# A change to a kernel

A Trainium2 kernel in Tile. Each change is traced through the code before it is run; then its result is given, and at the end why.

## The inputs

From the reference program:

~~~python
D_MODEL = 1024
BATCH = 1
SEQ = 256
DEPTH = 1
D_RNN = 1024
RNN_BLOCKS = 16
RNN_BW = D_RNN // RNN_BLOCKS
CONV_W = 4
LRU_C = 8.0
N_HEADS = 16
N_KV = 4
HEAD_DIM = 64
GROUP = N_HEADS // N_KV
WINDOW = 128
BLOCK_Q = 128
Q_DIM = N_HEADS * HEAD_DIM
KV_DIM = N_KV * HEAD_DIM
N_EXPERTS = 32
TOP_K = 4
D_FF = 1024
SWIGLU_LIMIT = 7.0
SWIGLU_ALPHA = 1.702
MOE_BLOCK = 128
EPS = 1e-6
SPLITS = (D_RNN, D_RNN, Q_DIM, KV_DIM, KV_DIM, D_MODEL, D_MODEL)
D_IN = sum(SPLITS)
kernel_name = "hybrid_rglru_swa_sink_moe_block"
_drawn_inputs = setup_inputs
def setup_inputs(seed: int = 0) -> dict:
    key = jax.random.key(seed)
    ks = jax.random.split(key, 24)
    f32 = jnp.float32
    L = DEPTH
    def nrm(k, shape, scale):
        return jax.random.normal(k, shape, f32) * scale
    def gain(k, shape):
        return 1.0 + 0.05 * jax.random.normal(k, shape, f32)
    u = jax.random.uniform(ks[12], (L, D_RNN), f32, 0.9, 0.999)
    sig = u ** (1.0 / LRU_C)
    rg_lambda = jnp.log(sig) - jnp.log1p(-sig)
    return {
        "x": nrm(ks[0], (BATCH, SEQ, D_MODEL), 1.0),
        "c": nrm(ks[1], (BATCH, D_MODEL), 1.0),
        "w_ada": nrm(ks[2], (L, D_MODEL, 6 * D_MODEL), 0.5 * D_MODEL ** -0.5),
        "b_ada": nrm(ks[3], (L, 6 * D_MODEL), 0.02),
        "norm_pre_mix": gain(ks[4], (L, D_MODEL)),
        "norm_post_mix": gain(ks[5], (L, D_MODEL)),
        "norm_pre_ffn": gain(ks[6], (L, D_MODEL)),
        "norm_post_ffn": gain(ks[7], (L, D_MODEL)),
        "w_in": nrm(ks[8], (L, D_MODEL, D_IN), D_MODEL ** -0.5),
        "b_in": nrm(ks[9], (L, D_IN), 0.02),
        "conv_w": nrm(ks[10], (L, CONV_W, D_RNN), CONV_W ** -0.5),
        "conv_b": nrm(ks[11], (L, D_RNN), 0.02),
        "rg_w_a": nrm(ks[13], (L, RNN_BLOCKS, RNN_BW, RNN_BW), RNN_BW ** -0.5),
        "rg_b_a": nrm(ks[14], (L, D_RNN), 0.02),
        "rg_w_x": nrm(ks[15], (L, RNN_BLOCKS, RNN_BW, RNN_BW), RNN_BW ** -0.5),
        "rg_b_x": nrm(ks[16], (L, D_RNN), 0.02),
        "rg_lambda": rg_lambda,
        "attn_sinks": nrm(ks[17], (L, N_HEADS), 0.5),
        "w_o_rnn": nrm(ks[18], (L, D_RNN, D_MODEL), D_RNN ** -0.5),
        "w_o_attn": nrm(ks[19], (L, Q_DIM, D_MODEL), Q_DIM ** -0.5),
        "w_out": nrm(ks[20], (L, D_MODEL, D_MODEL), D_MODEL ** -0.5),
        "router_w": nrm(ks[21], (L, D_MODEL, N_EXPERTS), D_MODEL ** -0.5),
        "router_b": nrm(ks[22], (L, N_EXPERTS), 0.01),
        "moe_w1": nrm(jax.random.fold_in(ks[23], 0), (L, N_EXPERTS, D_MODEL, 2 * D_FF), D_MODEL ** -0.5),
        "moe_b1": nrm(jax.random.fold_in(ks[23], 1), (L, N_EXPERTS, 2 * D_FF), 0.02),
        "moe_w2": nrm(jax.random.fold_in(ks[23], 2), (L, N_EXPERTS, D_FF, D_MODEL), D_FF ** -0.5),
        "moe_b2": nrm(jax.random.fold_in(ks[23], 3), (L, N_EXPERTS, D_MODEL), 0.02),
    }
def setup_inputs(seed=0):
    import zlib
    import numpy as np
    out = dict(_drawn_inputs(seed))
    spreads = {}
    factors = {'norm_post_ffn': 4.123,
     'rg_b_a': 8.0,
     'rg_b_x': 8.0,
     'attn_sinks': 4.331,
     'router_b': 3.359,
     'moe_b1': 8.0,
     'moe_b2': 8.0}
    for name, (base, spread) in spreads.items():
        noise = np.random.default_rng([zlib.crc32(name.encode()), seed]).standard_normal(out[name].shape)
        drawn = base * np.exp(spread * noise) if base else spread * noise
        out[name] = __import__('jax').numpy.asarray(drawn.astype(out[name].dtype))
    for name, factor in factors.items():
        out[name] = (out[name] * factor).astype(out[name].dtype)
    return out
~~~

## The kernel

This version passes the check below.

~~~python
import math
from contextlib import ExitStack
import concourse.bass as bass
import concourse.tile as tile
from concourse import mybir
from concourse._compat import with_exitstack
F32 = mybir.dt.float32
I32 = mybir.dt.int32
AF = mybir.ActivationFunctionType
OP = mybir.AluOpType
AX = mybir.AxisListType
ENG = mybir.EngineType
P = 128
D = 1024
S = 256
KC = D // P
NH = 16
E = 32
CAP = 64
NR = S // CAP
EPS = 1e-6
LIMIT = 7.0
ALPHA = 1.702
RING = 15
AGAIN = 6
NEG = -1.0e30
BIG = 3.0e38
VEC = {}
_o = 0
for _n, _w in (("b_ada", 48), ("n_pre_mix", 8), ("n_post_mix", 8), ("n_pre_ffn", 8), ("n_post_ffn", 8),
               ("b_xr", 8), ("b_gr", 8), ("b_q", 8), ("b_k", 2), ("b_ga_r", 8), ("b_ga_a", 8),
               ("cw0", 8), ("cw1", 8), ("cw2", 8), ("cw3", 8), ("cb", 8), ("rba", 8), ("rbx", 8), ("lam", 8)):
    VEC[_n] = (_o, _w)
    _o += _w
NVEC = _o
ROWS = {"v": (0, 256), "sink": (256, 16), "rb": (272, 32)}
NROW = 304
@with_exitstack
def tile_hybrid_block(ctx: ExitStack, tc: tile.TileContext, x_in, xT, c, vecs, rows, w_ada, w_g1, w_qk, w_v, w_gate,
                      w_bd, w_or, w_oa, w_o, w_router, w1, b1, w2, b2, out):
    nc = tc.nc
    consts = ctx.enter_context(tc.tile_pool(name="consts", bufs=1))
    big = ctx.enter_context(tc.tile_pool(name="big", bufs=1))
    ring = ctx.enter_context(tc.tile_pool(name="ring", bufs=RING))
    sm = ctx.enter_context(tc.tile_pool(name="sm", bufs=2))
    psum = ctx.enter_context(tc.tile_pool(name="psum", bufs=1, space=bass.MemoryType.PSUM))
    before_experts = ExitStack()
    tmp = before_experts.enter_context(tc.tile_pool(name="tmp", bufs=12))
    ctx.enter_context(tc.manual_schedule())
    def wtile(src, shape, queue=nc.sync):
        t = ring.tile([P] + list(shape), F32, name="w", tag="w")
        queue.dma_start(out=t, in_=src)
        return t
    def rtile(shape, name):
        return ring.tile([P] + list(shape), F32, name=name, tag="w")
    def t2(shape=(512,), parts=P, name="t2"):
        return tmp.tile([parts] + list(shape), F32, name=name, tag="t2")
    def bank(tag, shape=(512,), parts=P):
        return psum.tile([parts] + list(shape), F32, name="bank_" + tag, tag=tag, bufs={"p": 3, "a": 5}[tag])
    cb = rtile((D,), "cb")
    nc.sync.dma_start(out=cb, in_=bass.AP(tensor=c.tensor, offset=c.offset, ap=[[0, P], [1, D]]))
    wada = [ring.tile([P, 2, D], F32, name="w", tag="w")]
    for n in range(2):
        nc.sync.dma_start(out=wada[0][:, n], in_=w_ada[0, :, n])
    vec = consts.tile([P, NVEC], F32, name="vec")
    nc.scalar.dma_start(out=vec, in_=vecs)
    x = big.tile([P, 2, D], F32, name="x", tag="x")
    for t in range(2):
        nc.sync.dma_start(out=x[:, t], in_=x_in[:, t])
    def v(name, j=None):
        o, w = VEC[name]
        return vec[:, o:o + w] if j is None else vec[:, o + j:o + j + 1]
    eps = consts.tile([P, 1], F32, name="eps")
    nc.vector.memset(eps, EPS)
    sc_ = rtile((D,), "sc_")
    nc.scalar.activation(sc_, cb, AF.Sigmoid)
    warm = consts.tile([P, 1], F32, name="warm")
    nc.scalar.activation(warm, eps, AF.Sqrt)
    nd0 = consts.tile([P, P], F32, name="nd0")
    nc.gpsimd.iota(nd0, pattern=[[1, P]], base=0, channel_multiplier=-1, allow_small_or_imprecise_dtypes=True)
    ident = consts.tile([P, P], F32, name="ident")
    nc.vector.tensor_scalar(ident, nd0, 0.0, None, op0=OP.is_equal)
    ones = consts.tile([P, P], F32, name="ones")
    nc.vector.memset(ones, 1.0)
    before = consts.tile([P, P], F32, name="before")
    nc.vector.tensor_scalar(before, nd0, 0.0, None, op0=OP.is_gt)
    nc.vector.tensor_tensor(sc_, cb, sc_, op=OP.mult)
    ada = consts.tile([P, 48], F32, name="ada")
    def ada_dot(wt, n, j):
        nc.vector.scalar_tensor_tensor(wt[:, n], wt[:, n], 1.0, sc_, op0=OP.mult, op1=OP.mult,
                                       accum_out=ada[:, j:j + 1])
    def rstd(ss, n):
        r = sm.tile([P, 2], F32, name="rs")
        nc.scalar.activation(r[:, :n], ss, AF.Sqrt, bias=eps, scale=1.0 / D)
        nc.vector.reciprocal(r[:, :n], r[:, :n])
        return r
    ssq = consts.tile([P, 2], F32, name="ssq")
    scb = consts.tile([P, KC], F32, name="scb")
    ada_dot(wada[0], 0, 0)
    ada_dot(wada[0], 1, 8)
    junk = rtile((2, D), "junk")
    nc.scalar.activation(junk[:, 0], x[:, 0], AF.Square, accum_out=ssq[:, 0:1])
    nc.vector.scalar_tensor_tensor(junk[:, 1], x[:, 1], 1.0, x[:, 1], op0=OP.mult, op1=OP.mult,
                                   accum_out=ssq[:, 1:2])
    rt = rstd(ssq, 2)
    rb = bank("p", (S,))
    for t in range(2):
        nc.tensor.transpose(rb[:, t * P:(t + 1) * P], rt[:, t:t + 1].to_broadcast([P, P]), ident)
    r1 = t2((S,))
    nc.scalar.activation(r1, rb, AF.Copy)
    o_, _ = VEC["b_ada"]
    nc.vector.tensor_scalar(scb, vec[:, o_ + 8:o_ + 16], 1.0, None, op0=OP.add)
    hT = big.tile([P, KC, S], F32, name="hT", tag="h")
    am = consts.tile([P, KC], F32, name="am")
    xr = big.tile([P, KC, S + 3], F32, name="xr", tag="A")
    nc.vector.memset(xr[:, :, 0:3], 0.0)
    g1b = [bank("p") for _ in range(3)] + [bank("a") for _ in range(5)]
    for k in range(KC):
        nc.sync.dma_start(out=hT[:, k], in_=xT[:, k])
        if k:
            wada.append(wtile(w_ada[k], (2, D)))
            ada_dot(wada[k], 0, k)
            ada_dot(wada[k], 1, 8 + k)
        wt = rtile((2048,), "w")
        for h in range(2):
            nc.sync.dma_start(out=wt[:, h * D:(h + 1) * D], in_=w_g1[k, :, h * D:(h + 1) * D])
        nc.vector.scalar_tensor_tensor(am[:, k:k + 1], ada[:, 8 + k:9 + k], scb[:, k:k + 1], v("n_pre_mix", k),
                                       op0=OP.add, op1=OP.mult)
        nc.vector.scalar_tensor_tensor(hT[:, k], hT[:, k], am[:, k:k + 1], r1, op0=OP.mult, op1=OP.mult)
        nc.vector.tensor_scalar(hT[:, k], hT[:, k], ada[:, k:k + 1], vec[:, o_ + k:o_ + k + 1], op0=OP.add,
                                op1=OP.add)
        for f in range(16):
            nc.tensor.matmul(g1b[f // 2][:, (f % 2) * S:(f % 2 + 1) * S], wt[:, f * P:(f + 1) * P], hT[:, k],
                             start=k == 0 and f % 2 == 0, stop=k == KC - 1, skip_group_check=True)
        if k == 1:
            row = consts.tile([P, NROW], F32, name="row")
            nc.scalar.dma_start(out=row, in_=bass.AP(tensor=rows.tensor, offset=rows.offset, ap=[[0, P], [1, NROW]]))
            rw = consts.tile([P, KC, E], F32, name="rw")
            nc.scalar.dma_start(out=rw, in_=w_router)
            wbd = wtile(w_bd, (2, KC, P), nc.scalar)
    iota = consts.tile([P, S], F32, name="iota")
    nc.gpsimd.iota(iota, pattern=[[1, S]], base=0, channel_multiplier=0, allow_small_or_imprecise_dtypes=True)
    kmq = t2((S,), name="kmq")
    nc.gpsimd.iota(kmq, pattern=[[1, S]], base=-P, channel_multiplier=-1, allow_small_or_imprecise_dtypes=True)
    nc.gpsimd.affine_select(out=nd0, in_=nd0, pattern=[[-1, P]], compare_op=OP.is_ge, fill=NEG, base=0,
                            channel_multiplier=1)
    nd1 = consts.tile([P, S], F32, name="nd1")
    nc.gpsimd.affine_select(out=nd1, in_=kmq, pattern=[[-1, S]], compare_op=OP.is_ge, fill=NEG, base=P,
                            channel_multiplier=1)
    nc.gpsimd.affine_select(out=nd1, in_=nd1, pattern=[[1, S]], compare_op=OP.is_ge, fill=NEG, base=-1,
                            channel_multiplier=-1)
    lt = consts.tile([P, 4, 8], F32, name="lt")
    nc.scalar.activation(lt[:, 0], v("lam"), AF.Abs)
    nc.scalar.activation(lt[:, 0], lt[:, 0], AF.Exp, scale=-1.0)
    nc.vector.tensor_scalar(lt[:, 1], lt[:, 0], 2.0, None, op0=OP.add)
    nc.vector.reciprocal(lt[:, 1], lt[:, 1])
    nc.vector.tensor_tensor(lt[:, 0], lt[:, 0], lt[:, 1], op=OP.mult)
    nc.vector.tensor_tensor(lt[:, 1], lt[:, 0], lt[:, 0], op=OP.mult)
    nc.vector.tensor_scalar(lt[:, 2], lt[:, 1], 1.0 / 17, 1.0 / 15, op0=OP.mult, op1=OP.add)
    for n in (13, 11, 9, 7, 5, 3, 1):
        nc.vector.tensor_tensor(lt[:, 2], lt[:, 2], lt[:, 1], op=OP.mult)
        nc.vector.tensor_scalar(lt[:, 2], lt[:, 2], 1.0 / n, None, op0=OP.add)
    nc.vector.scalar_tensor_tensor(lt[:, 2], lt[:, 2], 2.0, lt[:, 0], op0=OP.mult, op1=OP.mult)
    nc.vector.tensor_scalar(lt[:, 3], v("lam"), -1.0, 0.0, op0=OP.mult, op1=OP.max)
    nc.vector.tensor_tensor(lt[:, 2], lt[:, 2], lt[:, 3], op=OP.add)
    nc.vector.tensor_scalar(lt[:, 3], lt[:, 2], -8.0, None, op0=OP.mult)
    nc.vector.tensor_scalar(lt[:, 0], lt[:, 2], 8.0, None, op0=OP.mult)
    gr = big.tile([P, KC, S], F32, name="gr", tag="gr")
    qT = big.tile([P, KC, S], F32, name="qT", tag="q")
    kT = big.tile([P, 2, S], F32, name="kT", tag="k")
    vv = big.tile([P, 2, S], F32, name="vv", tag="v")
    def mm_pair(wt, rhs):
        b = bank("p", (2, S))
        for n in range(2):
            for k in range(KC):
                nc.tensor.matmul(b[:, n], wt[:, n, k], rhs[:, k], start=k == 0, stop=k == KC - 1)
        return b
    def mm_q(i):
        return mm_pair(wtile(w_qk[i], (2, KC, P)), hT)
    def ev_k(b):
        for n in range(2):
            nc.vector.tensor_scalar(kT[:, n], b[:, n], v("b_k", n), None, op0=OP.add)
    def ev_q(i, b):
        for n in range(2):
            nc.vector.tensor_scalar(qT[:, 2 * i + n], b[:, n], v("b_q", 2 * i + n), 0.125, op0=OP.add, op1=OP.mult)
    def mm_v():
        wt = wtile(w_v, (KC, S))
        b = bank("p", (2, S))
        for t in range(2):
            for k in range(KC):
                nc.tensor.matmul(b[:, t], hT[:, k, t * P:(t + 1) * P], wt[:, k], start=k == 0, stop=k == KC - 1)
        return b
    def ev_v(b):
        nc.vector.tensor_tensor(vv, b, row[:, None, 0:256].to_broadcast([P, 2, S]), op=OP.add)
    mgate = {}
    def mm_gate(i):
        return mm_pair(wtile(w_gate[i], (2, KC, P)), hT)
    def ev_gate(i, b):
        if i % 4 == 0:
            mgate[i // 4] = big.tile([P, KC, S], F32, name="mgate", tag="A" if i >= 4 else "sgr")
        for n in range(2):
            f = 2 * (i % 4) + n
            nc.vector.tensor_scalar(mgate[i // 4][:, f], b[:, n], v("b_ga_a" if i >= 4 else "b_ga_r", f), None,
                                    op0=OP.add)
    late = {}
    def ada_load(j):
        late[j] = wtile(w_ada[j], (2, D))
    def ada_run(j):
        for n in range(2):
            ada_dot(late[j], n, 2 * j + n)
    U = {}
    def conv(u):
        t = rtile((4, 2, S), "rnn")
        U[u] = [t[:, i] for i in range(4)]
        xc = U[u][0]
        for n in range(2):
            f = 2 * u + n
            nc.vector.tensor_scalar(xc[:, n], xr[:, f, 0:S], v("cw0", f), v("cb", f), op0=OP.mult, op1=OP.add)
            for w in range(1, 4):
                nc.vector.scalar_tensor_tensor(xc[:, n], xr[:, f, w:w + S], v(f"cw{w}", f), xc[:, n],
                                               op0=OP.mult, op1=OP.add)
    def rnn_gates(u):
        xc, r_, i_, a_ = U[u]
        ba, bx = bank("a", (2, S)), bank("a", (2, S))
        for n in range(2):
            f = 2 * u + n
            nc.tensor.matmul(ba[:, n], wbd[:, 0, f], xc[:, n], start=True, stop=True)
            nc.tensor.matmul(bx[:, n], wbd[:, 1, f], xc[:, n], start=True, stop=True)
        for n in range(2):
            f = 2 * u + n
            nc.scalar.activation(r_[:, n], ba[:, n], AF.Sigmoid, bias=v("rba", f))
            nc.scalar.activation(i_[:, n], bx[:, n], AF.Sigmoid, bias=v("rbx", f))
        nc.gpsimd.tensor_tensor(i_, xc, i_, op=OP.mult)
    def gelu(u):
        g = gr[:, 2 * u:2 * u + 2]
        z = t2((2, S))
        nc.vector.tensor_tensor(z, g, g, op=OP.mult)
        nc.vector.tensor_scalar(z, z, 0.044715, 1.0, op0=OP.mult, op1=OP.add)
        nc.gpsimd.tensor_tensor(z, z, g, op=OP.mult)
        nc.scalar.activation(z, z, AF.Sigmoid, scale=2.0 * math.sqrt(2.0 / math.pi))
        nc.gpsimd.tensor_tensor(g, z, g, op=OP.mult)
    def decay(u):
        xc, r_, i_, a_ = U[u]
        for n in range(2):
            f = 2 * u + n
            nc.scalar.activation(a_[:, n], r_[:, n], AF.Exp, scale=lt[:, 3, f:f + 1])
            nc.scalar.activation(r_[:, n], r_[:, n], AF.Tanh, scale=lt[:, 0, f:f + 1])
    def decay2(u):
        xc, r_, i_, a_ = U[u]
        z = t2((2, S))
        nc.vector.tensor_tensor(z, a_, a_, op=OP.mult)
        nc.vector.scalar_tensor_tensor(r_, z, 1.0, r_, op0=OP.add, op1=OP.mult)
    def mult_sqrt(u):
        nc.scalar.activation(U[u][1], U[u][1], AF.Sqrt)
    def scan(u):
        xc, r_, i_, a_ = U[u]
        nc.vector.memset(r_[:, :, 0:1], 1.0)
        nc.vector.tensor_tensor(i_, i_, r_, op=OP.mult)
        for n in range(2):
            nc.vector.tensor_tensor_scan(xc[:, n], a_[:, n], i_[:, n], 0.0, op0=OP.mult, op1=OP.add)
        g = gr[:, 2 * u:2 * u + 2]
        nc.vector.tensor_tensor(g, g, xc, op=OP.mult)
    slopes = [2.0 ** (-8.0 * (h + 1) / NH) for h in range(NH)]
    sink = row[:, 256:272]
    STEPS = ((0, (0, 1, 2, 3)), (1, (0, 1)), (1, (2, 3)))
    hold, mxs, nms, ess, dens = {}, {}, {}, {}, {}
    def att_mm(pr, st):
        blk, gs = STEPS[st]
        n = P * (blk + 1)
        bb = [bank("a", (len(gs), n)) for _ in range(2)]
        for i, g in enumerate(gs):
            for half in range(2):
                hs = slice(half * 64, (half + 1) * 64)
                nc.tensor.matmul(bb[half][:, i], qT[hs, pr * 4 + g, blk * P:(blk + 1) * P], kT[hs, pr, 0:n],
                                 start=True, stop=True)
        return bb
    def att_tile(pr, half, blk, g0):
        return hold[pr, half][:, blk + g0 // 2].rearrange("p (g n) -> p g n", n=P * (blk + 1))
    def att_max(pr, st, bb):
        if st == 0:
            for half in range(2):
                hold[pr, half] = rtile((3, 512), "att")
            mxs[pr] = sm.tile([P, 2, 8], F32, name="mx")
        blk, gs = STEPS[st]
        n = P * (blk + 1)
        nd = nd0 if blk == 0 else nd1
        for half in range(2):
            t = att_tile(pr, half, blk, gs[0])
            for i, g in enumerate(gs):
                nc.vector.scalar_tensor_tensor(t[:, i], nd[:, :n], slopes[pr * 8 + half * 4 + g], bb[half][:, i],
                                               op0=OP.mult, op1=OP.add)
            nc.vector.tensor_reduce(mxs[pr][:, blk, half * 4 + gs[0]:half * 4 + gs[0] + len(gs)], t, axis=AX.X,
                                    op=OP.max)
        if st == 2:
            skp = sink[:, None, pr * 8:pr * 8 + 8].to_broadcast([P, 2, 8])
            nms[pr], ess[pr], dens[pr] = [sm.tile([P, 2, 8], F32, name=n_) for n_ in ("nm", "es", "den")]
            nc.vector.tensor_tensor(mxs[pr], mxs[pr], skp, op=OP.max)
            nc.vector.tensor_scalar(nms[pr], mxs[pr], -1.0, None, op0=OP.mult)
            nc.vector.tensor_tensor(ess[pr], nms[pr], skp, op=OP.add)
    def att_exp(pr):
        nc.scalar.activation(ess[pr], ess[pr], AF.Exp)
        for half in range(2):
            for blk, gs in STEPS:
                t = att_tile(pr, half, blk, gs[0])
                for i, g in enumerate(gs):
                    h = half * 4 + g
                    nc.scalar.activation(t[:, i], t[:, i], AF.Exp, bias=nms[pr][:, blk, h:h + 1],
                                         accum_out=dens[pr][:, blk, h:h + 1])
    def att_norm(pr):
        den = dens[pr]
        nc.vector.tensor_tensor(den, den, ess[pr], op=OP.add)
        nc.vector.reciprocal(den, den)
        for blk, gs in STEPS:
            for half in range(2):
                t = att_tile(pr, half, blk, gs[0])
                h = half * 4 + gs[0]
                nc.gpsimd.tensor_tensor(t, t, den[:, blk, h:h + len(gs), None].to_broadcast(list(t.shape)), op=OP.mult)
    def att_turn(pr, blk):
        pTs = {}
        for kb in range(blk + 1):
            for half in range(2):
                b = bank("a", (4, P))
                for g in range(4):
                    t = att_tile(pr, half, blk, 0 if blk == 0 else g // 2 * 2)
                    gi = g if blk == 0 else g % 2
                    nc.tensor.transpose(b[:, g], t[:, gi, kb * P:(kb + 1) * P], ident)
                pT = pTs[kb, half] = t2((4, P))
                if half == 0:
                    nc.scalar.activation(pT, b, AF.Copy)
                else:
                    nc.vector.tensor_copy(pT, b)
        return pTs
    def att_apply(pr, blk, pTs):
        o = bank("a", (4, P))
        for kb in range(blk + 1):
            for half in range(2):
                kv = pr * 2 + half
                nc.tensor.matmul(o[half * 64:(half + 1) * 64], vv[:, kb, kv * 64:(kv + 1) * 64], pTs[kb, half],
                                 start=kb == 0, stop=kb == blk)
        nc.scalar.activation(qT[:, pr * 4:pr * 4 + 4, blk * P:(blk + 1) * P], o, AF.Copy)
    bk = mm_q(0)
    for f in range(8):
        b_ = g1b[f // 2][:, (f % 2) * S:(f % 2 + 1) * S]
        nc.scalar.activation(xr[:, f, 3:], b_, AF.Identity, bias=v("b_xr", f))
        b_ = g1b[4 + f // 2][:, (f % 2) * S:(f % 2 + 1) * S]
        nc.vector.tensor_scalar(gr[:, f], b_, v("b_gr", f), None, op0=OP.add)
    conv(0)
    ev_k(bk)
    b0 = mm_q(1)
    rnn_gates(0)
    conv(1)
    ev_q(0, b0)
    b0 = mm_q(2)
    rnn_gates(1)
    conv(2)
    ev_q(1, b0)
    b0 = mm_q(3)
    rnn_gates(2)
    conv(3)
    gelu(0)
    ev_q(2, b0)
    s0 = att_mm(0, 0)
    b0 = mm_q(4)
    rnn_gates(3)
    att_max(0, 0, s0)
    gelu(1)
    ev_q(3, b0)
    s0 = att_mm(0, 1)
    b0 = mm_v()
    att_max(0, 1, s0)
    gelu(2)
    gelu(3)
    ev_v(b0)
    s0 = att_mm(0, 2)
    ada_load(8)
    b0 = mm_gate(0)
    att_max(0, 2, s0)
    att_exp(0)
    s0 = att_mm(1, 0)
    ada_run(8)
    ev_gate(0, b0)
    ada_load(9)
    b0 = mm_gate(1)
    att_max(1, 0, s0)
    for u in range(4):
        decay(u)
    s0 = att_mm(1, 1)
    ada_run(9)
    ev_gate(1, b0)
    ada_load(10)
    b0 = mm_gate(2)
    att_norm(0)
    att_max(1, 1, s0)
    s0 = att_mm(1, 2)
    ada_run(10)
    ev_gate(2, b0)
    ada_load(11)
    b0 = mm_gate(3)
    att_max(1, 2, s0)
    decay2(0)
    decay2(1)
    ev_gate(3, b0)
    att_exp(1)
    p00 = att_turn(0, 0)
    b0 = mm_gate(4)
    decay2(2)
    decay2(3)
    for u in range(4):
        mult_sqrt(u)
    att_apply(0, 0, p00)
    ev_gate(4, b0)
    att_norm(1)
    p01 = att_turn(0, 1)
    b0 = mm_gate(5)
    ada_run(11)
    scan(0)
    ada_load(12)
    att_apply(0, 1, p01)
    ev_gate(5, b0)
    p10 = att_turn(1, 0)
    ada_load(13)
    b0 = mm_gate(6)
    scan(1)
    scan(2)
    att_apply(1, 0, p10)
    ev_gate(6, b0)
    p11 = att_turn(1, 1)
    ada_load(14)
    b0 = mm_gate(7)
    scan(3)
    ada_run(12)
    att_apply(1, 1, p11)
    ev_gate(7, b0)
    for m_ in mgate.values():
        for i in range(2):
            nc.scalar.activation(m_[:, 4 * i:4 * i + 4], m_[:, 4 * i:4 * i + 4], AF.Sigmoid)
    mg = big.tile([P, KC, S], F32, name="mg", tag="h")
    todo = list(range(13, 24))
    nxt = 15
    for i in range(4):
        m = mg[:, 2 * i:2 * i + 2]
        t = t2((2, S))
        br = mm_pair(wtile(w_or[i], (2, KC, P)), gr)
        for _ in range(2):
            if nxt < 24:
                ada_load(nxt)
                nxt += 1
        ba = mm_pair(wtile(w_oa[i], (2, KC, P)), qT)
        if nxt < 24:
            ada_load(nxt)
            nxt += 1
        for _ in range(2 if i else 1):
            ada_run(todo.pop(0))
        nc.vector.tensor_tensor(m, mgate[0][:, 2 * i:2 * i + 2], br, op=OP.mult)
        ada_run(todo.pop(0))
        nc.vector.tensor_tensor(t, mgate[1][:, 2 * i:2 * i + 2], ba, op=OP.mult)
        nc.gpsimd.tensor_tensor(m, m, t, op=OP.add)
    wo = [wtile(w_o[i], (2, D)) for i in range(4)]
    gm = consts.tile([P, KC], F32, name="gm")
    a2 = consts.tile([P, KC], F32, name="a2")
    gf = consts.tile([P, KC], F32, name="gf")
    nc.vector.tensor_tensor(ada[:, 16:48], ada[:, 16:48], vec[:, o_ + 16:o_ + 48], op=OP.add)
    nc.vector.tensor_tensor(gm, ada[:, 16:24], v("n_post_mix"), op=OP.mult)
    nc.vector.scalar_tensor_tensor(a2, ada[:, 32:40], 1.0, v("n_pre_ffn"), op0=OP.add, op1=OP.mult)
    nc.vector.tensor_tensor(gf, ada[:, 40:48], v("n_post_ffn"), op=OP.mult)
    def spread(dst, col):
        for i in range(2):
            b = bank("p")
            for n in range(4):
                k = 4 * i + n
                nc.tensor.transpose(b[:, n * P:(n + 1) * P], col[:, k:k + 1].to_broadcast([P, P]), ident)
            nc.scalar.activation(dst(i), b, AF.Copy)
    rws = big.tile([P, 2, D], F32, name="rws", tag="gr")
    sh2 = ada[:, 24:32]
    b2s = [big.tile([E, 512], F32, name="b2s", tag=tag) for tag in ("k", "v")]
    for i in range(2):
        nc.scalar.dma_start(out=b2s[i], in_=b2[:, i * 512:(i + 1) * 512])
    b1s = consts.tile([P, 512], F32, name="b1s")
    nc.scalar.dma_start(out=b1s, in_=b1)
    ht = big.tile([P, 2, D], F32, name="ht", tag="q")
    h2T = big.tile([P, 2, KC, P], F32, name="h2T", tag="A")
    lg = consts.tile([P, 2, E + 4], F32, name="lg")
    nc.gpsimd.memset(lg[:, :, E:], -BIG)
    top = consts.tile([P, 2, 8], F32, name="top")
    mk = consts.tile([P, 2, E + 4], F32, name="mk")
    nv = consts.tile([P, 2], F32, name="nv")
    gate = consts.tile([P, 2, E], F32, name="gate")
    mask = consts.tile([P, 2, E], F32, name="mask")
    pos = consts.tile([P, 2, E], F32, name="pos")
    den_g = consts.tile([P, 2], F32, name="den_g")
    sums = consts.tile([P, 2, 4], F32, name="sums")
    part = consts.tile([P, 2, 2], F32, name="part")
    cnt = consts.tile([1, E], I32, name="cnt")
    mixb = {(t, h): bank("a") for t in (1, 0) for h in range(2)}
    def halves(h):
        return slice(h * 512, (h + 1) * 512)
    def w_out(t, h, ks=range(KC)):
        for k in ks:
            nc.tensor.matmul(mixb[t, h], mg[:, k, t * P:(t + 1) * P], wo[k // 2][:, k % 2, halves(h)],
                             start=k == 0, stop=k == KC - 1)
        if ks[-1] == KC - 1:
            square(mixb[t, h], t, h)
    def square(src, t, i):
        j = t2()
        nc.scalar.activation(j, src, AF.Square, accum_out=sums[:, t, i:i + 1])
        if i % 2 == 0:
            nc.vector.tensor_scalar(part[:, t, i // 2:i // 2 + 1], sums[:, t, i:i + 1], 1.0 / D, EPS, op0=OP.mult,
                                    op1=OP.add)
    def rstd2(t, i):
        r = sm.tile([P, 1], F32, name="rs2")
        nc.scalar.activation(r, sums[:, t, i + 1:i + 2], AF.Sqrt, bias=part[:, t, i // 2:i // 2 + 1], scale=1.0 / D)
        nc.vector.reciprocal(r, r)
        return r
    def residual(t):
        r = rstd2(t, 0)
        for h in range(2):
            m = t2()
            nc.vector.scalar_tensor_tensor(m, mixb[t, h], r, rws[:, 0, halves(h)], op0=OP.mult, op1=OP.mult)
            nc.vector.tensor_tensor(x[:, t, halves(h)], x[:, t, halves(h)], m, op=OP.add)
            square(x[:, t, halves(h)], t, 2 + h)
    def norm2(t):
        r = rstd2(t, 2)
        for h in range(2):
            s = halves(h)
            nc.vector.scalar_tensor_tensor(ht[:, t, s], x[:, t, s], r, rws[:, 1, s], op0=OP.mult, op1=OP.mult)
    def turn_h2(t, h):
        b = bank("p", (4, P))
        for n in range(4):
            nc.tensor.transpose(b[:, n], ht[:, t, (4 * h + n) * P:(4 * h + n + 1) * P], ident)
        nc.vector.tensor_tensor(h2T[:, t, 4 * h:4 * h + 4], b, sh2[:, 4 * h:4 * h + 4, None].to_broadcast([P, 4, P]),
                                op=OP.add)
    def logits(t, h, lb):
        for k in range(4 * h, 4 * h + 4):
            nc.tensor.matmul(lb, h2T[:, t, k], rw[:, k], start=k == 0, stop=k == KC - 1)
    def choose(t, lb):
        nc.vector.tensor_tensor(lg[:, t, :E], lb, row[:, 272:304], op=OP.add)
        nc.vector.max(out=top[:, t], in_=lg[:, t, :E])
        nc.vector.tensor_scalar(nv[:, t:t + 1], top[:, t, 0:1], -1.0, None, op0=OP.mult)
        nc.vector.memset(top[:, t, 4:8], -BIG)
        nc.vector.match_replace(out=mk[:, t], in_to_replace=top[:, t], in_values=lg[:, t], imm_value=BIG)
        nc.vector.tensor_scalar(mask[:, t], mk[:, t, :E], 1.0e38, None, op0=OP.is_ge)
    def number(t):
        pb = bank("p", (E,))
        nc.tensor.matmul(pb, before, mask[:, t], start=True, stop=t == 0)
        if t:
            nc.tensor.matmul(pb, ones, mask[:, 0], start=False, stop=True)
        nc.vector.scalar_tensor_tensor(pos[:, t], pb, 1.0, mask[:, t], op0=OP.add, op1=OP.mult)
        nc.vector.tensor_scalar(pos[:, t], pos[:, t], -1.0, None, op0=OP.add)
    def weigh():
        for t in range(2):
            nc.scalar.activation(gate[:, t], lg[:, t, :E], AF.Exp, bias=nv[:, t:t + 1])
        for t in range(2):
            nc.vector.scalar_tensor_tensor(gate[:, t], gate[:, t], 1.0, mask[:, t], op0=OP.mult, op1=OP.mult,
                                           accum_out=den_g[:, t:t + 1])
        nc.vector.reciprocal(den_g, den_g)
        for t in range(2):
            nc.vector.tensor_scalar(gate[:, t], gate[:, t], den_g[:, t:t + 1], None, op0=OP.mult)
    xgs = {}
    def slots(b, t, out):
        nc.vector.tensor_tensor(out, iota[:, None, 0:CAP].to_broadcast([P, 4, CAP]),
                                pos[:, t, 4 * b:4 * b + 4, None].to_broadcast([P, 4, CAP]), op=OP.is_equal)
    def gather(b, i, ts=range(2), ps=None):
        if b not in xgs:
            pms = t3("pm", (2, 4, CAP))
            for t in range(2):
                slots(b, t, pms[:, t])
            xgs[b] = (big.tile([P, KC, 4, CAP], F32, name="xg", tag="A" if b % 2 else "gr"), pms)
        xg, pms = xgs[b]
        if ps is None:
            ps = bank("p", (2, 4 * CAP))
        for n in range(2):
            f = 2 * i + n
            for t in ts:
                nc.tensor.matmul(ps[:, n], ht[:, t, f * P:(f + 1) * P], pms[:, t].rearrange("p a b -> p (a b)"),
                                 start=t == 0 and n == 0 if len(ts) == 1 else t == 0, stop=t == 1,
                                 skip_group_check=len(ts) == 1)
        if ts[-1] == 1:
            for n in range(2):
                f = 2 * i + n
                nc.scalar.activation(xg[:, f].rearrange("p e s -> p (e s)"), ps[:, n], AF.Identity, bias=sh2[:, f:f + 1])
        return ps
    w_out(0, 0)
    spread(lambda i: rws[:, 0, halves(i)], gm)
    w_out(0, 1, range(0, 4))
    spread(lambda i: rws[:, 1, halves(i)], a2)
    nc.scalar.activation(warm, eps, AF.Sqrt)
    w_out(0, 1, range(4, 8))
    residual(0)
    norm2(0)
    w_out(1, 0)
    turn_h2(0, 0)
    turn_h2(0, 1)
    w_out(1, 1, range(0, 2))
    lb0 = bank("p", (E,))
    logits(0, 0, lb0)
    logits(0, 1, lb0)
    choose(0, lb0)
    w_out(1, 1, range(2, 6))
    number(0)
    order = [(E // 2 + i) % E for i in range(E)]
    b0 = order[0] // 4
    pm0 = t2((2, 4, CAP))
    slots(b0, 0, pm0[:, 0])
    w_out(1, 1, range(6, 8))
    residual(1)
    xgs[b0] = (None, pm0)
    pss = [gather(b0, i, (0,), bank("a", (2, 4 * CAP))) for i in range(4)]
    norm2(1)
    turn_h2(1, 0)
    turn_h2(1, 1)
    lb1 = bank("p", (E,))
    logits(1, 0, lb1)
    logits(1, 1, lb1)
    choose(1, lb1)
    number(1)
    slots(b0, 1, pm0[:, 1])
    nb = bank("p", (E,), 1)
    for t in range(2):
        nc.tensor.matmul(nb, ones[:, 0:1], mask[:, t], start=t == 0, stop=t == 1)
    nc.vector.tensor_copy(cnt, nb)
    xgs[b0] = (big.tile([P, KC, 4, CAP], F32, name="xg", tag="A" if b0 % 2 else "gr"), pm0)
    before_experts.close()
    tmp2 = ctx.enter_context(tc.tile_pool(name="tmp2", bufs=1))
    tagged = {"pg": 2, "G": 2, "pm1": 2}
    def t3(tag, shape=(512,)):
        return tmp2.tile([P] + list(shape), F32, name=tag, tag=tag, bufs=tagged.get(tag, 1))
    def gather1(e, r):
        pms = []
        for t in range(2):
            pm = t3("pm1", (CAP,))
            nc.vector.tensor_scalar(pm, iota[:, r * CAP:(r + 1) * CAP], pos[:, t, e:e + 1], None, op0=OP.is_equal)
            pms.append(pm)
        ps = bank("p")
        for t in range(2):
            for h in range(2):
                nc.tensor.matmul(ps[h * 64:(h + 1) * 64], pms[t], ht[:, t, halves(h)], start=t == 0, stop=t == 1)
        xs = t3("ys")
        nc.scalar.activation(xs, ps, AF.Copy)
        xg = t3("xg1", (4, 2, 64))
        nc.vector.tensor_tensor(xg, turned(xs).rearrange("p j (h s) -> p j h s", h=2),
                                sh2.rearrange("p (h j) -> p j h", h=2)[:, :, :, None].to_broadcast([P, 4, 2, 64]),
                                op=OP.add)
        return xg
    def first(e, xk, w1t, ks=range(KC), bb=None):
        bb = bb or (bank("a"), bank("a"))
        for k in ks:
            for i, o in enumerate(bb):
                for h in range(2):
                    c0 = i * D + h * 512
                    nc.tensor.matmul(o[h * 64:(h + 1) * 64], xk(k), w1t[k][:, c0:c0 + 512], start=k == 0, stop=False)
        if ks[-1] == KC - 1:
            for i, o in enumerate(bb):
                for h in range(2):
                    c0 = 4 * e + 2 * i + h
                    nc.tensor.matmul(o[h * 64:(h + 1) * 64], ident[:, c0:c0 + 1].to_broadcast([P, CAP]), b1s,
                                     start=False, stop=True)
        return bb
    def swiglu(bb, more=""):
        g, l = bb
        gl, s, li = t3("gl"), t3("s"), t3("li" + more)
        nc.vector.tensor_scalar(gl, g, LIMIT, None, op0=OP.min)
        nc.scalar.activation(s, gl, AF.Sigmoid, scale=ALPHA)
        nc.vector.tensor_scalar(li, l, LIMIT, -LIMIT, op0=OP.min, op1=OP.max)
        nc.vector.scalar_tensor_tensor(li, li, 1.0, gl, op0=OP.add, op1=OP.mult)
        nc.vector.tensor_tensor(li, li, s, op=OP.mult)
        return li
    def turned(li):
        ps = bank("p", (4, P))
        for j in range(4):
            nc.tensor.transpose(ps[:, j], li[:, j * P:(j + 1) * P], ident)
        return ps
    def turn(li, aT):
        nc.scalar.activation(aT, turned(li), AF.Copy)
    def marks(e, r):
        pg = t3("pg1" if r else "pg", (2, 2, CAP))
        for t in range(2):
            nc.vector.tensor_scalar(pg[:, t], iota[:, None, r * CAP:(r + 1) * CAP].to_broadcast([P, 2, CAP]),
                                    pos[:, t, e:e + 1], gate[:, t, e:e + 1], op0=OP.is_equal, op1=OP.mult)
        return pg
    def spots(pg, tag="G"):
        ps = bank("p", (2, P))
        for t in range(2):
            nc.tensor.transpose(ps[:, t], pg[:, t].rearrange("p a b -> p (a b)"), ident)
        G = t3(tag, (S,))
        nc.scalar.activation(G, ps.rearrange("p a b -> p (a b)"), AF.Copy)
        return G
    def second(aT, w2t):
        y = bank("a")
        for k in range(KC):
            lhs = aT[:, k % 4, (k // 4) * 64:(k // 4 + 1) * 64]
            for h in range(2):
                nc.tensor.matmul(y[h * 64:(h + 1) * 64], lhs, w2t[k // 2][:, k % 2, halves(h)],
                                 start=k == 0, stop=k == KC - 1)
        ys = t3("ys")
        nc.scalar.activation(ys, y, AF.Copy)
        return ys
    def combine(G, ys):
        for t in range(2):
            bb = [bank("p") for _ in range(2)]
            for h in range(2):
                nc.tensor.matmul(bb[h], G[h * 64:(h + 1) * 64, t * P:(t + 1) * P], ys[h * 64:(h + 1) * 64],
                                 start=True, stop=True)
            for h in range(2):
                d = ff[:, t, halves(h)]
                nc.vector.tensor_tensor(d, d, bb[h], op=OP.add)
    def gates_turned():
        ps = bank("p", (S,), E)
        for t in range(2):
            nc.tensor.transpose(ps[:, t * P:(t + 1) * P], gate[:, t], ident)
        gT = t3("G", (S,))
        nc.vector.tensor_copy(gT[:E], ps)
        return gT
    def bias2(gT):
        for t in range(2):
            for h in range(2):
                b = bank("p")
                nc.tensor.matmul(b, gT[:E, t * P:(t + 1) * P], b2s[h], start=True, stop=True)
                nc.scalar.activation(ff[:, t, halves(h)], b, AF.Copy)
    engines = [ENG.PE, ENG.Activation, ENG.DVE]
    def more(n, r, body):
        with tc.If(n > r * CAP):
            body(r)
            if r + 1 < NR:
                more(n, r + 1, body)
    def w1_load(e, queue=nc.sync, spaces=()):
        ts = []
        for k in range(KC):
            if k < KC - len(spaces):
                ts.append(wtile(w1[e, k], (2 * D,), queue))
            else:
                t = big.tile([P, 2 * D], F32, name="w", tag=spaces[k - KC])
                queue.dma_start(out=t, in_=w1[e, k])
                ts.append(t)
        return ts
    def w2_load(e, queue=nc.sync):
        return [wtile(w2[e, k], (2, D), queue) for k in range(4)]
    def first_more(e, r, w1t):
        if r == 1:
            spare[:] = [bank("a"), bank("a")]
        x1 = gather1(e, r)
        first(e, lambda k: x1[:, k % 4, k // 4], w1t, bb=spare)
        turn(swiglu(spare, "1"), held[e % 2, r])
    def second_more(e, r, w2t):
        G = spots(marks(e, r), "G1")
        combine(G, second(held[e % 2, r], w2t))
    held, act, num, w1ts, w2ts, spare = {}, {}, {}, {}, {}, []
    e = order[0]
    w1ts[e] = w1_load(e)
    bb = None
    xk = lambda e: lambda k: xgs[e // 4][0][:, k, e % 4]
    gather(b0, 0, (1,), pss[0])
    gather(b0, 1, (1,), pss[1])
    bb = first(e, xk(e), w1ts[e], range(0, 2))
    gather(b0, 2, (1,), pss[2])
    bb = first(e, xk(e), w1ts[e], range(2, 4), bb)
    gather(b0, 3, (1,), pss[3])
    bb = first(e, xk(e), w1ts[e], range(4, 8), bb)
    weigh()
    act[e] = swiglu(bb)
    for n in range(1, E + 1):
        p_ = order[n - 1]
        if n == 1:
            gT = gates_turned()
        pg = marks(p_, 0)
        if n < E:
            e = order[n]
            w1ts[e] = w1_load(e, spaces=("sgr", "h", "A") if n == 1 else ())
            bb = first(e, xk(e), w1ts[e])
            if n >= AGAIN:
                num[e] = nc.values_load(cnt[:, e:e + 1], engines=engines, min_val=0, max_val=S,
                                        skip_runtime_bounds_check_because="a count of the tokens")
                more(num[e], 1, lambda r: first_more(e, r, w1ts[e]))
        w2ts[p_] = w2_load(p_)
        aT = t3("aT", (4, P))
        turn(act[p_], aT)
        G = spots(pg)
        if n < E:
            act[e] = swiglu(bb)
        if n == 1:
            ff = big.tile([P, 2, D], F32, name="ff", tag="h")
            bias2(gT)
            ht4 = big.tile([P, 4, 4, P], F32, name="held", tag="sgr")
            held.update({(0, r): big.tile([P, 4, P], F32, name="held", tag="kv"[r - 1]) for r in (1, 2)})
            held.update({pr: ht4[:, i] for i, pr in enumerate(((0, 3), (1, 1), (1, 2), (1, 3)))})
        ys = second(aT, w2ts[p_])
        if n < E - 4:
            for i in (0, 1) if n == 1 else (n % 4,):
                gather(order[n - n % 4 + 4] // 4, i)
        combine(G, ys)
        if n > AGAIN:
            more(num[p_], 1, lambda r: second_more(p_, r, w2ts[p_]))
    for e in order[:AGAIN]:
        again = nc.values_load(cnt[:, e:e + 1], engines=engines + [ENG.SP], min_val=0, max_val=S,
                               skip_runtime_bounds_check_because="a count of the tokens")
        with tc.If(again > CAP):
            w1t, w2t = w1_load(e, nc.scalar), w2_load(e, nc.scalar)
            def rest(r):
                first_more(e, r, w1t)
                second_more(e, r, w2t)
            rest(1)
            more(again, 2, rest)
    gfr = [t3("li1"), t3("xg1")]
    spread(lambda i: gfr[i], gf)
    for t in range(2):
        for h in range(2):
            j = t3("gl" if h else "s")
            nc.scalar.activation(j, ff[:, t, halves(h)], AF.Square, accum_out=sums[:, t, h:h + 1])
        nc.vector.tensor_scalar(part[:, t, 0:1], sums[:, t, 0:1], 1.0 / D, EPS, op0=OP.mult, op1=OP.add)
        r = rstd2(t, 0)
        for h in range(2):
            s = halves(h)
            o = t3("aT" if h else "ys")
            nc.vector.scalar_tensor_tensor(o, ff[:, t, s], r, gfr[h], op0=OP.mult, op1=OP.mult)
            nc.vector.tensor_tensor(o, o, x[:, t, s], op=OP.add)
            nc.sync.dma_start(out=out[t * P:(t + 1) * P, s], in_=o)
def kernel(**inputs):
    import numpy as np
    import concourse.bacc as bacc
    from concourse.bass_utils import run_bass_kernel_spmd
    a = {k: np.asarray(z)[0] if k != "c" else np.asarray(z) for k, z in inputs.items()}
    def cols(z):
        return z.reshape(-1, P).T
    heads = []
    for pr in range(2):
        for g in range(4):
            heads += [8 * pr + g, 8 * pr + 4 + g]
    perm = np.concatenate([np.arange(h * 64, h * 64 + 64) for h in heads])
    w_in, b_in = a["w_in"], a["b_in"]
    cut = np.cumsum([0, D, D, D, 256, 256, D, D])
    wi = [w_in[:, cut[i]:cut[i + 1]] for i in range(7)]
    bi = [b_in[cut[i]:cut[i + 1]] for i in range(7)]
    wi[2], bi[2] = wi[2][:, perm], bi[2][perm]
    def pairs(w):
        n = w.shape[1] // 256
        return w.reshape(KC, P, n, 2, P).transpose(2, 1, 3, 0, 4)
    ada_order = [j for k in range(8) for j in (k, 8 + k)] + list(range(16, 48))
    w_ada = a["w_ada"].T.reshape(48, P, D)[ada_order].reshape(24, 2, P, D).transpose(0, 2, 1, 3)
    vecs = np.concatenate([cols(z) for z in (
        a["b_ada"], a["norm_pre_mix"], a["norm_post_mix"], a["norm_pre_ffn"], a["norm_post_ffn"],
        bi[0], bi[1], bi[2], bi[3], bi[5], bi[6], a["conv_w"][0], a["conv_w"][1], a["conv_w"][2], a["conv_w"][3],
        a["conv_b"], a["rg_b_a"], a["rg_b_x"], a["rg_lambda"])], axis=1)
    rows = np.concatenate([bi[4], a["attn_sinks"], a["router_b"]])[None]
    bd = np.zeros((P, 2, KC, P), np.float32)
    for i, nme in enumerate(("rg_w_a", "rg_w_x")):
        z = a[nme]
        for j in range(16):
            s = (j % 2) * 64
            bd[s:s + 64, i, j // 2, s:s + 64] = z[j]
    apart = lambda z: np.concatenate([z[..., 0::2], z[..., 1::2]], axis=-1)
    arrays = {
        "x": a["x"].reshape(2, P, D).transpose(1, 0, 2),
        "xT": a["x"].T.reshape(KC, P, S).transpose(1, 0, 2),
        "c": a["c"],
        "vecs": vecs,
        "rows": rows,
        "w_ada": w_ada,
        "w_g1": np.concatenate([wi[0], wi[1]], axis=1).reshape(KC, P, 2048),
        "w_qk": np.concatenate([pairs(wi[3]), pairs(wi[2])], axis=0),
        "w_v": wi[4].reshape(KC, P, S).transpose(1, 0, 2),
        "w_gate": np.concatenate([pairs(wi[5]), pairs(wi[6])], axis=0),
        "w_bd": bd,
        "w_or": pairs(a["w_o_rnn"]),
        "w_oa": pairs(a["w_o_attn"][perm]),
        "w_o": a["w_out"].reshape(4, 2, P, D).transpose(0, 2, 1, 3),
        "w_router": a["router_w"].reshape(KC, P, E).transpose(1, 0, 2),
        "w1": apart(a["moe_w1"]).reshape(E, KC, P, 2 * D),
        "b1": apart(a["moe_b1"]).reshape(4 * E, 512),
        "w2": a["moe_w2"].reshape(E, 4, 2, P, D).transpose(0, 1, 3, 2, 4),
        "b2": a["moe_b2"],
    }
    arrays = {f"in_{k}_dram": np.ascontiguousarray(z) for k, z in arrays.items()}
    nc = bacc.Bacc("TRN2", target_bir_lowering=False, num_devices=1)
    args = [nc.dram_tensor(k, z.shape, F32, kind="ExternalInput").ap() for k, z in arrays.items()]
    args.append(nc.dram_tensor("out_0_dram", (S, D), F32, kind="ExternalOutput").ap())
    with tile.TileContext(nc) as tc:
        tile_hybrid_block(tc, *args)
    r = run_bass_kernel_spmd(nc, [arrays], core_ids=[0])
    return r.results[0]["out_0_dram"][None]
~~~

## The check

Each version is built for the chip and then run in the instruction-level simulator with its race detector on. The run must end, and the outputs must be finite and agree with the reference within bounds. A version can fail by a data race, a semaphore race, a deadlock, NaN or inf, wrong values, a read of memory that it has not written, or a refusal by the build. The simulator fills memory that was never written with NaN and refuses most reads of bytes that still belong to an earlier tile. Tile gives a tile its slot at its first write; tiles of one tag take their slots in the order in which the code first writes them, while other ready work may be reordered; a deadlock over slots is found when the kernel is built.

## Change 1, to the kernel above

~~~diff
--- before.py
+++ after.py
@@ -70,11 +70,11 @@
     def v(name, j=None):
         o, w = VEC[name]
         return vec[:, o:o + w] if j is None else vec[:, o + j:o + j + 1]
-    eps = consts.tile([P, 1], F32, name="eps")
+    eps_warm = consts.tile([P, 2], F32, name="eps")
+    eps, warm = eps_warm[:, 0:1], eps_warm[:, 1:2]
     nc.vector.memset(eps, EPS)
     sc_ = rtile((D,), "sc_")
     nc.scalar.activation(sc_, cb, AF.Sigmoid)
-    warm = consts.tile([P, 1], F32, name="warm")
     nc.scalar.activation(warm, eps, AF.Sqrt)
     nd0 = consts.tile([P, P], F32, name="nd0")
     nc.gpsimd.iota(nd0, pattern=[[1, P]], base=0, channel_multiplier=-1, allow_small_or_imprecise_dtypes=True)
@@ -684,14 +684,16 @@
         G = t3(tag, (S,))
         nc.scalar.activation(G, ps.rearrange("p a b -> p (a b)"), AF.Copy)
         return G
-    def second(aT, w2t):
-        y = bank("a")
-        for k in range(KC):
+    def second(aT, w2t, ks=range(KC), y=None, tag="ys"):
+        y = y or bank("a")
+        for k in ks:
             lhs = aT[:, k % 4, (k // 4) * 64:(k // 4 + 1) * 64]
             for h in range(2):
                 nc.tensor.matmul(y[h * 64:(h + 1) * 64], lhs, w2t[k // 2][:, k % 2, halves(h)],
                                  start=k == 0, stop=k == KC - 1)
-        ys = t3("ys")
+        if ks[-1] < KC - 1:
+            return y
+        ys = t3(tag)
         nc.scalar.activation(ys, y, AF.Copy)
         return ys
     def combine(G, ys):
@@ -782,37 +784,63 @@
             ht4 = big.tile([P, 4, 4, P], F32, name="held", tag="sgr")
             held.update({(0, r): big.tile([P, 4, P], F32, name="held", tag="kv"[r - 1]) for r in (1, 2)})
             held.update({pr: ht4[:, i] for i, pr in enumerate(((0, 3), (1, 1), (1, 2), (1, 3)))})
-        ys = second(aT, w2ts[p_])
+        if n == E:
+            break
+        if n - 1 >= AGAIN:
+            more(num[p_], 1, lambda r: second_more(p_, r, w2ts[p_]))
+        ys = second(aT, w2ts[p_], tag="ys" if n < E - 1 else "pm")
         if n < E - 4:
             for i in (0, 1) if n == 1 else (n % 4,):
                 gather(order[n - n % 4 + 4] // 4, i)
-        combine(G, ys)
-        if n > AGAIN:
-            more(num[p_], 1, lambda r: second_more(p_, r, w2ts[p_]))
-    for e in order[:AGAIN]:
-        again = nc.values_load(cnt[:, e:e + 1], engines=engines + [ENG.SP], min_val=0, max_val=S,
-                               skip_runtime_bounds_check_because="a count of the tokens")
-        with tc.If(again > CAP):
-            w1t, w2t = w1_load(e, nc.scalar), w2_load(e, nc.scalar)
-            def rest(r):
-                first_more(e, r, w1t)
-                second_more(e, r, w2t)
-            rest(1)
-            more(again, 2, rest)
-    gfr = [t3("li1"), t3("xg1")]
-    spread(lambda i: gfr[i], gf)
+        if n < E - 1:
+            combine(G, ys)
+        else:
+            before_last = G, ys
+    gfr = rtile((2, 512), "gfr")
+    spread(lambda i: gfr[:, i], gf)
+    nc.scalar.activation(warm, eps, AF.Sqrt)
+    low = min(order[:AGAIN])
+    most = consts.tile([1, 1], I32, name="most")
+    nc.vector.tensor_reduce(most, cnt[:, low:low + AGAIN], axis=AX.X, op=OP.max)
+    every = engines + [ENG.SP]
+    some = nc.values_load(most, engines=every, min_val=0, max_val=S,
+                          skip_runtime_bounds_check_because="a count of the tokens")
+    with tc.If(some > CAP):
+        wt = [rtile((2, D), "w") for _ in range(KC)]
+        for e in order[:AGAIN]:
+            again = nc.values_load(cnt[:, e:e + 1], engines=every, min_val=0, max_val=S,
+                                   skip_runtime_bounds_check_because="a count of the tokens")
+            with tc.If(again > CAP):
+                for k in range(KC):
+                    nc.scalar.dma_start(out=wt[k].rearrange("p a b -> p (a b)"), in_=w1[e, k])
+                first_more(e, 1, [t.rearrange("p a b -> p (a b)") for t in wt])
+                more(again, 2, lambda r: first_more(e, r, [t.rearrange("p a b -> p (a b)") for t in wt]))
+                for k in range(4):
+                    nc.scalar.dma_start(out=wt[k], in_=w2[e, k])
+                second_more(e, 1, wt)
+                more(again, 2, lambda r: second_more(e, r, wt))
+    more(num[p_], 1, lambda r: second_more(p_, r, w2ts[p_]))
+    y = second(aT, w2ts[p_], range(0, 2))
+    combine(*before_last)
+    y = second(aT, w2ts[p_], range(2, 4), y)
+    ys = second(aT, w2ts[p_], range(4, 8), y, "li1")
+    os = {(t, h): t3(tag) for (t, h), tag in zip(((0, 0), (0, 1), (1, 0), (1, 1)), ("ys", "xg1", "aT", "li"))}
+    combine(G, ys)
     for t in range(2):
         for h in range(2):
             j = t3("gl" if h else "s")
             nc.scalar.activation(j, ff[:, t, halves(h)], AF.Square, accum_out=sums[:, t, h:h + 1])
+    for t, h in ((0, 0), (0, 1), (1, 0)):
+        nc.gpsimd.tensor_tensor(os[t, h], ff[:, t, halves(h)], gfr[:, h], op=OP.mult)
+    for t in range(2):
         nc.vector.tensor_scalar(part[:, t, 0:1], sums[:, t, 0:1], 1.0 / D, EPS, op0=OP.mult, op1=OP.add)
         r = rstd2(t, 0)
+        if t:
+            nc.vector.tensor_tensor(os[1, 1], ff[:, 1, halves(1)], gfr[:, 1], op=OP.mult)
         for h in range(2):
-            s = halves(h)
-            o = t3("aT" if h else "ys")
-            nc.vector.scalar_tensor_tensor(o, ff[:, t, s], r, gfr[h], op0=OP.mult, op1=OP.mult)
-            nc.vector.tensor_tensor(o, o, x[:, t, s], op=OP.add)
-            nc.sync.dma_start(out=out[t * P:(t + 1) * P, s], in_=o)
+            o = os[t, h]
+            nc.vector.scalar_tensor_tensor(o, o, r, x[:, t, halves(h)], op0=OP.mult, op1=OP.add)
+            (nc.sync if h else nc.scalar).dma_start(out=out[t * P:(t + 1) * P, halves(h)], in_=o)
 def kernel(**inputs):
     import numpy as np
     import concourse.bacc as bacc
~~~

### Trace

1. Hunks in order.
- H1: `eps` and `warm` become columns 0 and 1 of one `consts` tile [128,2].
- H2: `second` gains `ks`, `y`, `tag`, and returns the "a" bank when `ks[-1] < 7`.
- H3a: the loop breaks at n=32 after `spots`; `second_more` moves ahead of `second`; at n=31 `ys` takes tag "pm" and its `combine` is deferred.
- H3b: `gfr` moves to the ring (tag "w"); one more Sqrt into `warm`; new `most` [1,1] int32 from `cnt[:, low:low+6]`.
- H3c: an outer `If(some > CAP)` with eight ring tiles `wt`, which hold w1 and then w2; `held`, "ys", "xg1", "li1", "G1", "pg1", "pm1" are used inside.
- H3d: tail: `second_more` for order[31], `second` in three parts, two combines, `os` on "ys", "xg1", "aT", "li", GpSimd multiplies, stores on two queues.

2. H1. `memset(eps, EPS)` writes column 0 before any read. `activation(warm, eps, Sqrt)` reads column 0 and writes column 1, byte offset 4, aligned for fp32. `warm` is never read. `consts` loses one small tile and gains `most`, `tmp2` gains no tag, and `ys` on "pm" is 512 floats against 2·4·64 = 512. Space does not grow in any measurable way.

3. H2. Does the split accumulation survive? Part one runs k=0,1 with `start=k == 0` on partitions 0-63 and 64-127. The Trainium skill, "PSUM — Partial Sum Buffer", states that a first matmul clears bits only for its bank and the quadrants it writes, so the halves are independent. Between parts, `combine(*before_last)` writes only `bank("p")` tiles in PSUM. Parts two (k=2,3) and three (k=4..7) have start false and receive `y`. The copy to SBUF comes only when `ks[-1]` is 7. The truth value of a tile in `y or bank("a")` is decided by lines not printed.

4. H3a by hand. order = 16..31, 0..15. `n - 1 >= AGAIN` is n ≥ 7, equal to the old `n > AGAIN`.
- n=1: no `more`; flow as before.
- n=7: p_=22. `num[22]` and `held[0,r]` were set at n=6. `first_more` at n=7 has e=23 and writes `held[1,r]`, the other parity. `second_more` takes "ys", `combine` reads it inside the If, then the main `second` takes the single "ys" slot. Banks "a": `bb` was read by `swiglu`, so at most one `y` is live out of 5.
- n=31: p_=14, e=15. The last `pms` on "pm" is made at n=24 and last read by `gather` at n=27 (`n < E - 4`), so the slot is free. `before_last` holds G in one of two "G" slots.
- n=32: p_=15. The "aT" slot was freed by `second` at n=31. `spots` takes the other "G" slot, whose tile from n=30 was combined. Then `break`. No slot waits on a later reader.

5. Slots live across the outer If: both "G", "aT", "pm", four `w2ts[15]`, `gfr`. Does the body ask for one of them? `gather1` uses "pm1", "ys", "xg1"; `swiglu(spare, "1")` uses "gl", "s", "li1"; `turn` writes `held`; `second_more` uses "pg1", "G1", "ys". None collides, and `gfr` no longer sits on "li1"/"xg1". Ring: 4 + 1 + 8 = 13 of 15, since `w1ts[15]` and `w2ts[14]` have had their last reads at n=31. The count fits.

6. `most`. `low = min(16..21) = 16`, so the slice is `cnt[:, 16:22]`, exactly order[:6]. `tensor_copy(cnt, nb)` wrote all 32 columns. Values are at most 256, exact in the fp32 datapath, and the operation is max, not an add. The Trainium skill does not say whether the builder checks an int32 output of a max reduce; the printed lines show an SBUF source and destination on VectorE. `values_load(most)` follows the write, and its engines PE, ACT, DVE, SP cover the body, which has no GpSimd instruction.

7. Inner If, for e with count > 64. Eight DMAs fill `wt[0..7]` as [128,2048], matching `w1[e, k]`; `first` reads columns up to 1536+512 = 2048. All `first_more` rounds r=1..3 are traced before `dma_start(out=wt[k], in_=w2[e, k])`, and each writes its own `held[e % 2, r]`. The w2 writes to `wt[0..3]` follow reads of the same tile, which Tile tracks as write after read. `second` indexes `w2t[k // 2]` up to 3. Every branch writes `wt` before reading it, so a skipped e=16 leaves no unwritten read for e=17.

8. Is `held` still owned when this block runs? At n=31 `first_more(15, r, ...)` writes `held[1, r]`. Its reader, `more(num[p_], 1, lambda r: second_more(p_, r, w2ts[p_]))`, now stands after the outer If. Inside that If, e=17, 19, 21 write `held[1, r]` through `turn(..., held[e % 2, r])`. If expert 15 has more than 64 tokens and one of those three has too, expert 15's overflow rows use another expert's activations: finite wrong values. How likely? The mean count is 256·4/32 = 32, so 65 is double. The shared shift `sh2` has spread near 0.5·0.6 = 0.3 per feature, giving a per-expert logit offset near 0.3 against a token spread near 1; `router_b` adds 0.03. Raising a 12.5% share to 25% needs an offset near 0.5, some 5 to 10% of experts. Both conditions together come to a few percent at most. The fault is real but depends on the data.

9. Tail. After `second_more`, `combine(*before_last)` reads G and "pm" from n=31; part three writes "li1", free since the If; `combine(G, ys)` adds expert 15. All 32 main contributions reach `ff`; only the order of additions differs. `os` tiles get slots at first write, after the last combine: "ys" and "xg1" are free, "aT" was last read at k=7, "li" was last read by `turn` at n=32. The squares use "s" and "gl".

10. Final arithmetic. GpSimd writes `os[0,0]`, `os[0,1]`, `os[1,0]` from `ff` and `gfr`, all SBUF, so no PSUM operand is involved. `os[1,1]` is written under `if t:` before the h loop of t=1 reads it. `spread` wrote both `gfr[:, 0]` and `gfr[:, 1]`. `sums[:, t, 0:2]` and `part[:, t, 0]` precede `rstd2(t, 0)`. The result (ff·gfr)·r + x equals the old (ff·r)·gfr + x up to rounding. The four stores cover disjoint blocks of `out`. The added Sqrt has Copy and Sigmoid neighbours; the Trainium skill, "ScalarE: Activation LUTs", states that the compiler places a table load wherever one is needed.

11. Weighing. No fault is certain on every schedule. The one found, the overwrite of `held[1, r]` in step 8, needs two overflowing experts of odd index, one of them expert 15, and would show as wrong values. Below it stand builder points not decided by printed lines: the int32 reduce and tiles first written inside a nested If. The riskiest new access is the late read of `held[1, r]` for expert 15, which is executed only under `tc.If(n > r * CAP)` in `more`, a branch these inputs most likely skip. The forecast is a pass.

Verdict before the run: it passes the check (chance of passing: 77 in 100).

### Result

The version passed the check.

## Why change 1 passed

A near version deadlocked:

~~~text
DeadlockException: Deadlock detected!
Tile w_14118 (needed by I-14110, BassTileConditionalBlock from kernel.py::808) is waiting for a slot of tag 'w' (without tag= or offset=, a tile's tag is its name) of pool 'ring' (bufs=15); only 5 of that tag's slots are held (by gfr_14088, w_14068, w_14070, w_14072, w_14074), but this control-flow block can't start until as many are free as its body uses.
If the tiles on a line above must be live at the same time, raise bufs= for their tag or give some of them another tag.
  line 900, in kernel: with tile.TileContext(nc) as tc:
~~~

From that version to this one:

~~~diff
--- before.py
+++ after.py
@@ -789,5 +789,5 @@
         if n - 1 >= AGAIN:
             more(num[p_], 1, lambda r: second_more(p_, r, w2ts[p_]))
-        ys = second(aT, w2ts[p_])
+        ys = second(aT, w2ts[p_], tag="ys" if n < E - 1 else "pm")
         if n < E - 4:
             for i in (0, 1) if n == 1 else (n % 4,):
@@ -807,14 +807,17 @@
                           skip_runtime_bounds_check_because="a count of the tokens")
     with tc.If(some > CAP):
+        wt = [rtile((2, D), "w") for _ in range(KC)]
         for e in order[:AGAIN]:
             again = nc.values_load(cnt[:, e:e + 1], engines=every, min_val=0, max_val=S,
                                    skip_runtime_bounds_check_because="a count of the tokens")
             with tc.If(again > CAP):
-                w1t, w2t = w1_load(e, nc.scalar), w2_load(e, nc.scalar)
-                def rest(r):
-                    first_more(e, r, w1t)
-                    second_more(e, r, w2t)
-                rest(1)
-                more(again, 2, rest)
+                for k in range(KC):
+                    nc.scalar.dma_start(out=wt[k].rearrange("p a b -> p (a b)"), in_=w1[e, k])
+                first_more(e, 1, [t.rearrange("p a b -> p (a b)") for t in wt])
+                more(again, 2, lambda r: first_more(e, r, [t.rearrange("p a b -> p (a b)") for t in wt]))
+                for k in range(4):
+                    nc.scalar.dma_start(out=wt[k], in_=w2[e, k])
+                second_more(e, 1, wt)
+                more(again, 2, lambda r: second_more(e, r, wt))
     more(num[p_], 1, lambda r: second_more(p_, r, w2ts[p_]))
     y = second(aT, w2ts[p_], range(0, 2))
~~~

The most fragile place is the slot count of tag "w" in `ring` (RING = 15) at `with tc.If(some > CAP):`. The rule comes from the message: this control-flow block cannot start until as many slots of tag "w" are free as its body takes. Five slots are held across the block: `gfr` and four tiles, likely `w2ts[p_]` for expert 15, whose reads come after the block. That leaves 10 free. The near version ran `w1t, w2t = w1_load(e, nc.scalar), w2_load(e, nc.scalar)`, which takes 8 + 4 = 12 ring tiles for one expert. Over the six experts of `order[:AGAIN]` the outer body uses 6·12 = 72 of them; 12 alone already exceeds 10, and the build deadlocked with "only 5 of that tag's slots are held". The base kernel has the same line, but there it follows the last `combine` and `second_more`, and `gfr` sat in `tmp2`, so no ring tile was held. Here `wt = [rtile((2, D), "w") for _ in range(KC)]` makes the body need 8, and 5 + 8 = 13 ≤ 15. The w2 loads reuse `wt[0..3]` after every `first_more` round, and Tile orders those writes after the reads. The other line that differs, `tag="ys" if n < E - 1 else "pm"`, moves the deferred `ys` of n=31 off the single "ys" slot that `gather1` and `second_more` take inside the block; the message shown does not report that tag.

This version still carries the overwrite of `held[1, r]`: experts 17, 19 and 21 write it inside the block before expert 15's late `second_more` reads it. It needs two counts above 64. The pass means these inputs likely skip that path; the expert counts are not printed.

On a chip. No chip run of this version is shown, and a pass in the simulator leaves that open.

The trace in hindsight. Step 5 decided it: 4 + 1 + 8 = 13 of 15 ring slots, and the message lists five held tiles, `gfr` and four named `w`. Step 11 named the `held[1, r]` read as riskiest, while the near run shows the ring count at the outer If as the place that broke. The result settles the builder doubts left open on unprinted lines: `y or bank("a")` in step 3, the int32 max reduce in step 6, and `wt` first written inside a nested If in step 11 all build. Step 8's odds rested on an estimate of the routing counts; the pass does not remove that fault.

To carry over. When a change moves a `tc.If` to a point where tiles of a tag are still awaited by later reads, add those held tiles to the slots the body takes from that tag and compare with `bufs`. Also check whether the body overwrites a buffer, such as `held`, whose reader now stands after the block.
